# A change to a kernel

A Trainium2 kernel in raw Bass. Each change is traced through the code before it is run; then its result is given, and at the end why.

## The inputs

From the reference program:

~~~python
D_MODEL = 2048
BATCH = 1
SEQ = 256
DEPTH = 1
DEC_BATCH = 8
DEC_SEQ = 1
PAST_LEN = 2048
PAGE_SIZE = 128
N_META = 16
N_HEADS = 8
DK = D_MODEL // 16
DV = D_MODEL // N_HEADS
D_CONV = D_MODEL
CONV_W = 3
D_FF = 11 * D_MODEL // 4
CHUNK = 128
EPS = 1e-6
D_IN_PROJ = 4 * D_CONV + 2 * N_HEADS * DK + 3 * N_HEADS * DV + 2 * N_HEADS
kernel_name = 'hybrid_shortconv_mlstm_decoder_step'
_drawn_inputs = setup_inputs
def setup_inputs(seed: int = 0) -> dict:
    key = jax.random.key(seed)
    ks = jax.random.split(key, 20)
    def nrm(k, shape, scale):
        return jax.random.normal(k, shape, jnp.float32) * scale
    return {
        'x_prompt': nrm(ks[0], (BATCH, SEQ, D_MODEL), 1.0),
        'x_sample': nrm(ks[1], (DEC_BATCH, DEC_SEQ, D_MODEL), 1.0),
        'state_mlstm_C': nrm(ks[2], (DEPTH, DEC_BATCH, N_HEADS, DK, DV), DK ** -0.5),
        'state_mlstm_n': nrm(ks[3], (DEPTH, DEC_BATCH, N_HEADS, DK), DK ** -0.5),
        'state_mlstm_m': nrm(ks[4], (DEPTH, DEC_BATCH, N_HEADS), 1.0),
        'state_shortconv': nrm(ks[5], (DEPTH, DEC_BATCH, CONV_W - 1, D_CONV), 0.5),
        'state_ffnconv': nrm(ks[6], (DEPTH, DEC_BATCH, CONV_W - 1, 2 * D_FF), 0.5),
        'meta_tokens': nrm(ks[7], (N_META, D_MODEL), 1.0),
        'norm1_g': 1.0 + nrm(ks[8], (DEPTH, D_MODEL), 0.02),
        'w_in': nrm(ks[9], (DEPTH, D_MODEL, D_IN_PROJ), D_MODEL ** -0.5),
        'b_if': jnp.concatenate([nrm(ks[10], (DEPTH, N_HEADS), 0.1),
                                 3.0 + nrm(ks[11], (DEPTH, N_HEADS), 0.5)], axis=-1),
        'w_shortconv': nrm(ks[12], (DEPTH, CONV_W, D_CONV), CONV_W ** -0.5),
        'w_out': nrm(ks[13], (DEPTH, D_MODEL, D_MODEL), D_MODEL ** -0.5),
        'norm2_g': 1.0 + nrm(ks[14], (DEPTH, D_MODEL), 0.02),
        'w_up': nrm(ks[15], (DEPTH, D_MODEL, 2 * D_FF), D_MODEL ** -0.5),
        'w_ffconv': nrm(ks[16], (DEPTH, CONV_W, 2 * D_FF), CONV_W ** -0.5),
        'w_down': nrm(ks[17], (DEPTH, D_FF, D_MODEL), D_FF ** -0.5),
        'norm_f_g': 1.0 + nrm(ks[18], (D_MODEL,), 0.02),
    }
def setup_inputs(seed=0):
    import zlib
    import numpy as np
    out = dict(_drawn_inputs(seed))
    spreads = {}
    factors = {'norm2_g': 2.904, 'norm_f_g': 2.826}
    for name, (base, spread) in spreads.items():
        noise = np.random.default_rng([zlib.crc32(name.encode()), seed]).standard_normal(out[name].shape)
        drawn = base * np.exp(spread * noise) if base else spread * noise
        out[name] = __import__('jax').numpy.asarray(drawn.astype(out[name].dtype))
    for name, factor in factors.items():
        out[name] = (out[name] * factor).astype(out[name].dtype)
    return out
~~~

## The kernel

This version passes the check below. Parts that the changes do not touch are left out, as marked.

~~~python
import numpy as np
import concourse.bass as bass
from concourse import mybir
from contextlib import ExitStack
def hybrid_decoder_step(nc, ins, outs, scratch_rows, scratch_v, scratch_q):
    f32, f32r = mybir.dt.float32, mybir.dt.float32r
    ALU, ACT = mybir.AluOpType, mybir.ActivationFunctionType
    (x_prompt, x_sample, state_C, state_n, state_m, state_sconv, state_fconv, meta, norm1_g,
     w_in, b_if, w_sconv, w_out, norm2_g, w_up, w_fconv, w_down, norm_f_g) = ins
    (y_prompt, y_sample, p_C, p_n, p_m, p_sconv, p_fconv,
     s_C, s_n, s_m, s_sconv, s_fconv) = outs
    P = 128
    D = w_in.shape[1]
# ... lines 14 to 16 left out
    H = state_C.shape[2]
    DK, DV = state_C.shape[3], state_C.shape[4]
# ... lines 19 to 21 left out
    KT = D // P
    FT = DFF // P
    TP = NMETA + SEQ
    NT = TP + NS
    CW = w_sconv.shape[1]
    C0 = NMETA - 2 * (CW - 1)
    M0 = NMETA - (CW - 1)
    NCU = NT - C0
    NM = NT - M0
    PM = TP - M0
    NF = NT - NMETA
    T2 = TP - 2 * P
    TL = NT - 2 * P
    NLAST = CW - 1 + NS
    OU, OC, OB = 0, D, 2 * D
    OQ = 3 * D
    OK = OQ + H * DK
    OV = OK + H * DK
# ... lines 40 to 43 left out
    GS = P // NS
    JG = DK // GS
    QC = DV + 8
    PB = 6 * KT + CW * 2 * FT + 8
    KU = 8
    RING = 4
# ... lines 50 to 63 left out
    Q1, Q2 = P - M0, 2 * P - M0
    W1 = PM
    W2 = W1 + PM - Q1
    WG = W2 + T2
# ... lines 68 to 73 stand in the diff
            return ctx.enter_context(nc.sbuf_tensor(name, shape, dt))
        def sem(name):
            return ctx.enter_context(nc.semaphore(name))
        xres = sb("xres", [P, KT, NT])
        xh = sb("xh", [P, KT, NT], f32r)
        xl = sb("xl", [P, KT, NT], f32r)
        w_raw = sb("w_raw", [P, RING, KU * P])
        w_hi = sb("w_hi", [P, RING, KU * P], f32r)
        w_lo = sb("w_lo", [P, RING, KU * P], f32r)
        ident = sb("ident", [P, P])
        ones = sb("ones", [P, P])
        vecs = sb("vecs", [P, 6 * KT + CW * 2 * FT])
        rbc = sb("rbc", [P, NT])
# ... lines 87 to 102 left out
        cursor = [0]
        def at(name, shape, dt=f32):
            size = int(np.prod(shape[1:])) * 4
            size = (size + 31) // 32 * 32
            t = nc.alloc_sbuf_tensor_at(name, shape, dt, offset=base + cursor[0])
            cursor[0] += size
            assert cursor[0] <= REGION, (name, cursor[0])
            return t
        mh = at("mh", [P, KT, NM], f32r)
        ml = at("ml", [P, KT, NM], f32r)
        c_st = at("c_st", [P, NS, DV])
        sample_0 = cursor[0]
        vg = at("vg", [P, DV])
        qkd_g = at("qkd_g", [P, 3 * JG])
        sacc = at("sacc", [P, 2, DV])
        qkd24 = at("qkd24", [3 * NS, DK])
        qkd = at("qkd", [P, NS, 3])
        kv = at("kv", [P, 2, DV])
        assert cursor[0] <= sample_0 + NS * DV * 4
# ... lines 122 to 130 stand in the diff
        arg = at("arg", [P, WN])
        wx_0 = cursor[0]
        p_lo = at("p_lo", [P, NM], f32r)
        cursor[0] = wx_0
# ... lines 135 to 141 left out
        pc = at("pc", [P, DV + 1])
        v24 = at("v24", [3 * NS, DV])
# ... lines 144 to 159 left out
        cursor[0] = 0
        x_tok = at("x_tok", [P, 3, D])
        var_rows = at("var_rows", [6 * KT, P])
# ... lines 163 to 170 stand in the diff
        ssq = at("ssq", [P, 3])
        rms = at("rms", [P, 3])
        msq = at("msq", [P, 3])
        rtok = at("rtok", [P, 3])
        assert cursor[0] <= 2 * KT * NM * 4
        cursor[0] = 2 * KT * NM * 4
# ... lines 177 to 179 left out
        gw = at("gw", [P, KT, 2 * H])
        gex = at("gex", [GR, NT])
        assert cursor[0] <= 2 * KT * NM * 4 + 2 * NS * DV * 4
        cursor[0] = 2 * KT * NM * 4 + 2 * NS * DV * 4 + 22 * 1024
        sq_junk = at("sq_junk", [P, D])
        cursor[0] = 2 * KT * NM * 4 + 2 * NS * DV * 4 + 30 * 1024
        diag = at("diag", [P, 3, P])
        gz = at("gz", [GR, NT])
        gabs = at("gabs", [GR, NT])
# ... lines 189 to 199 left out
        cursor[0] = 2 * KT * NM * 4
# ... lines 201 to 218 left out
        cursor[0] = 0
        hl = at("hl", [P, FC, NF], f32r)
        cursor[0] = hh_b
        hh = at("hh", [P, FC, NF], f32r)
        yt = at("yt", [P, 2, D])
        cursor[0] = FC * NF * 4
        ys = at("ys", [NS, D])
        cursor[0] = cursor_co
        uo = at("uo", [2 * FT, NLAST, P])
        bank = [ctx.enter_context(nc.psum_tensor(f"strip{i}", [P, 512], f32)) for i in range(RING)]
        aux = [ctx.enter_context(nc.psum_tensor(f"aux{i}", [P, 512], f32)) for i in range(4)]
        unit_landed = [sem(f"unit_landed{i}") for i in range(RING)]
        hi_done = sem("hi_done")
        lo_done = sem("lo_done")
        unit_used = sem("unit_used")
        evacuated = sem("evacuated")
        norm_in, params_in, states_in, gates_in = sem("norm_in"), sem("params_in"), sem("states_in"), sem("gates_in")
        x_in = [sem(f"x_in{q}") for q in range(4)]
        ends_in = sem("ends_in")
        first_lo, mp_done, bias_done = sem("first_lo"), sem("mp_done"), sem("bias_done")
# ... lines 239 to 241 left out
        x_turned, x_copied, x_kept, xh_done, xl_done = (
            sem("x_turned"), sem("x_copied"), sem("x_kept"), sem("xh_done"), sem("xl_done"))
        gw_split, gz_done, scale_done, msq_clear, bias_in = (
            sem("gw_split"), sem("gz_done"), sem("scale_done"), sem("msq_clear"), sem("bias_in"))
        ssq_done, ms_done, rms_done, rtok_done, diag_done = (
            sem("ssq_done"), sem("ms_done"), sem("rms_done"), sem("rtok_done"), sem("diag_done"))
        r_spread, r_done = sem("r_spread"), sem("r_done")
        f_turned, g_step, g_act = sem("f_turned"), sem("g_step"), sem("g_act")
# ... lines 250 to 252 left out
        c_first_in = sem("c_first_in")
        c_in, c_stored, vs_stored, vb_in, pc_stored = (
            sem("c_in"), sem("c_stored"), sem("vs_stored"), sem("vb_in"), sem("pc_stored"))
# ... lines 256 to 265 left out
        dec_done, kv_ready, c_updated, sacc_step = sem("dec_done"), sem("kv_ready"), sem("c_updated"), sem("sacc_step")
# ... lines 267 to 275 left out
            sem("fconv_step"), sem("sig_f"), sem("gg_done"), sem("hid_done"), sem("hid_split"))
        x3_step, y_turned, y_copied, ssqf_done, rf_step, rf_root, y_done, y1_done = (
            sem("x3_step"), sem("y_turned"), sem("y_copied"), sem("ssqf_done"), sem("rf_step"),
# ... lines 279 to 285 stand in the diff
        def out_of(s):
            return s + 1 + RING
        def col(c, j):
            return vecs[:, bass.ds(c * KT + j, 1)]
        @block.sync
        def _(sp):
# ... lines 292 to 294 left out
            sp.sem_inc(lo_done, RING)
            def load_x(q):
                for j, a, b, src in x_t:
                    c = slice(q * D // 4, (q + 1) * D // 4)
                    sp.dma_start(x_tok[a:b, j, c], src[:, c]).then_inc(x_in[q], 16)
            def load(u, slot, src, kk):
                sp.wait_ge(lo_done, u + 1)
                sp.dma_start(w_raw[:, slot, 0:kk * P].rearrange("p (k n) -> p k n", k=kk),
                             src).then_inc(unit_landed[slot], 16)
            w_in_v = w_in[0].rearrange("(k p) n -> p k n", p=P)
# ... lines 305 to 307 left out
            def load_strip(u, i, view, c):
                for h in range(2):
                    load(u + h, (i + h) % RING, view[:, h * KU:(h + 1) * KU, bass.ds(c, P)], KU)
            def front(n):
                for s, c in enumerate((OQ + n * DK, OK + n * DK, OV + n * DV, OV + n * DV + P)):
                    load_strip(n * HEAD_U + 2 * s, 2 * s, w_in_v, c)
# ... lines 314 to 329 stand in the diff
                sp.dma_start(var_rows[3 * KT:6 * KT, :], w_sconv[0].rearrange("c (j p) -> (c j) p", p=P))\
                 .then_inc(params_in, 16)
                sp.dma_start(wf_rows[:, :, :], w_fconv[0].rearrange("c (f p) -> f c p", p=P)).then_inc(params_in, 16)
                sp.wait_ge(const_done, 6)
                sp.dma_start(sc_rows[:, :, :], state_sconv[0].rearrange("b t (j p) -> (b t j) p", p=P)
                            .rearrange("(h r) p -> r h p", h=2)).then_inc(states_in, 16)
                sp.dma_start(n_rows[:, :], state_n[0].rearrange("b h k -> (b h) k")).then_inc(states_in, 16)
# ... lines 337 to 344 stand in the diff
                        load_strip(n * HEAD_U + 8 + 12 * jj + 2 * s, 2 * s, w_in_v, n * DV + o + jj * P)
            first_front()
            with sp.Fori(0, H - 1) as n:
# ... lines 348 to 350 left out
            with sp.Fori(0, KT // 4) as i:
                for q in range(4):
                    load_strip(i * 8 + (U_B + 2 * q), 2 * q, w_out_v, i * (4 * P) + q * P)
            for c in range(CH):
                u0 = U_C + c * U_CH
                with sp.Fori(1, FC // 2 + 1) as i:
# ... lines 357 to 366 left out
            for i, (t, h) in enumerate(((0, 0), (0, 1), (0, 2), (1, 2), (0, 3))):
                c = slice(h * D // 4, (h + 1) * D // 4)
                sp.wait_ge(y_done, i + 1)
                sp.dma_start(y_prompt[0, t * P:(t + 1) * P, c], yt[:, t, c]).then_inc(stored, 16)
            sp.wait_ge(y_done, 6)
            sp.dma_start(y_sample[:, 0, :], ys[:, :]).then_inc(stored, 16)
        @block.gpsimd
        def _(g):
            g.memset(ident[:, :], 0.0).then_inc(const_done, 1)
            g.memset(ones[:, :], 1.0).then_inc(const_done, 1)
            g.wait_ge(const_done, 2)
            g.affine_select(out=ident[:, :], in_=ident[:, :], compare_op=ALU.not_equal, fill=1.0,
                            base=0, pattern=[[-1, P]], channel_multiplier=1).then_inc(const_done, 1)
            g.memset(acc[:, :], 0.0).then_inc(const_done, 1)
            g.memset(msq[:, :], 1.0).then_inc(msq_clear, 1)
# ... lines 382 to 409 stand in the diff
            g.memset(arg[:, :], 0.0).then_inc(const_done, 1)
            g.memset(pt[:, :], 0.0).then_inc(const_done, 1)
            g.memset(v_tok[:, 0:2, :], 1.0).then_inc(const_done, 1)
# ... lines 413 to 415 left out
            g.memset(v_tok[0:T2, 2, DV:DV + 1], 1.0).then_inc(const_done, 1)
            for c0, q0, s0, nr, nq in ((0, M0, 0, P, PM), (W1, P, P, P, PM - Q1), (W2, 2 * P, 2 * P, T2, T2)):
                g.affine_select(out=mask[0:nr, c0:c0 + nq], in_=mask[0:nr, c0:c0 + nq], compare_op=ALU.is_ge,
# ... lines 419 to 422 left out
            def spread(lo, n):
# ... lines 424 to 428 left out
            g.tensor_tensor(pre_s[:, :, :], pre_s[:, :, :], ts, ALU.add).then_inc(pre_step, 1)
            def conv_state():
# ... lines 431 to 437 left out
                g.tensor_tensor(pre_f[:, :, :], pre_f[:, :, :], tmp_f[:, :, :], ALU.add).then_inc(pre_step, 1)
            dec = rb[:, R_DEC:R_DEC + NS]
            def back(n, first=False):
# ... lines 441 to 453 left out
                g.tensor_tensor(qkd[:, :, 1], k_t[:, TP:NT], wsc[:, :], ALU.mult).then_inc(qkd_done, 1)
# ... lines 455 to 458 left out
                g.tensor_tensor(sn[:, :], sn[:, :], qkd[:, :, 1], ALU.add).then_inc(sn_done, 1)
# ... lines 460 to 465 left out
                for jj in range(2):
# ... lines 467 to 470 left out
                    if jj == 0:
                        ps = n * PST
                        g.wait_ge(p_done, n + 1)
                        g.tensor_tensor(wx[:, Q1:PM], pt[:, Q1:PM], pt[:, W1:W2], ALU.add).then_inc(psum_step, 1)
# ... lines 475 to 477 left out
                        g.tensor_tensor(wx[:, Q2:PM], wx[:, Q2:PM], pt[:, W2:WG], ALU.add).then_inc(psum_step, 1)
                        g.wait_ge(psum_step, ps + 4)
                        g.tensor_tensor(p_hi[:, :], wx[:, 0:NM], ones[:, 0:1].broadcast_to([P, NM]), ALU.mult).then_inc(psum_step, 1)
# ... lines 481 to 501 stand in the diff
                    g.tensor_tensor(a_gated[:, :], bs[:, :], cv[:, :], ALU.mult).then_inc(a_done, 1)
                    g.wait_ge(a_done, j + 1)
                    g.wait_ge(sig_a, j + 1)
# ... lines 505 to 509 left out
                    g.wait_ge(h_step, n * HST + HST)
                    g.wait_ge(hs_step, n + 1)
                    g.tensor_tensor(so[:, :], so[:, :], h_t[:, jj, :], ALU.mult).then_inc(b_done, 1)
                    g.wait_ge(ag_done, j + 1)
# ... lines 514 to 519 stand in the diff
            with g.Fori(0, KT) as m:
                g.wait_ge(sq_done, m + 2)
                g.wait_ge(acc_done, m + 1)
                g.tensor_tensor(acc[:, :], acc[:, :], sqs[:, :], ALU.add).then_inc(acc_done, 1)
# ... lines 524 to 533 left out
            with g.Fori(KT, 2 * KT - 1) as m:
                g.wait_ge(sq_done, m + 2)
                g.wait_ge(acc_done, m + 1)
                g.tensor_tensor(acc[:, 0:NF], acc[:, 0:NF], sqs[:, 0:NF], ALU.add).then_inc(acc_done, 1)
        @block.scalar
        def _(act):
            def split_hi(u, slot, n16):
                act.wait_ge(unit_landed[slot], n16)
                act.wait_ge(unit_used, u + 1)
                act.activation(w_hi[:, slot, :], w_raw[:, slot, :], ACT.Copy).then_inc(hi_done, 1)
            def step(n, per, base_u, i):
                u4 = n * per + (base_u + i + RING)
                split_hi(u4, i % RING, n * (16 * per // RING) + 16 * ((base_u + i) // RING + 2))
            act.dma_start(var_rows[0:KT, :], norm1_g[0].rearrange("(j p) -> j p", p=P)).then_inc(norm_in, 16)
            act.dma_start(x_tok[0:NMETA, 0, :], meta).then_inc(ends_in, 16)
            act.dma_start(x_tok[T2:TL, 2, :], x_sample[:, 0, :]).then_inc(ends_in, 16)
            act.wait_ge(norm_turned, 1)
            act.activation(vecs[:, 0:KT], aux[0][:, 0:KT], ACT.Copy).then_inc(copied, 1)
# ... lines 552 to 564 stand in the diff
                    act.wait_ge(ssq_done, j)
                act.activation(sq_junk[0:r, :], x_tok[0:r, j, :], ACT.Square, accum_out=ssq[0:r, j:j + 1])\
                 .then_inc(ssq_done, 1)
            act.wait_ge(const_done, 5)
            act.activation(scale_t[:, :], ones[:, 0:NS], ACT.Copy, scale=KSCALE).then_inc(scale_done, 1)
            act.wait_ge(ends_in, 16 * 2)
            for q in range(4):
                act.wait_ge(x_in[q], 16 * 3)
            for j in range(3):
                squares(j)
            state_C_v = state_C[0].rearrange("b h (g j) v -> h g b (j v)", j=JG)
            s_C_v = s_C[0].rearrange("b h (g j) v -> h g b (j v)", j=JG)
# ... lines 577 to 583 stand in the diff
                        act.wait_ge(params_turned, 1)
                        act.activation(vecs[:, KT:], aux[0][:, KT:6 * KT + CW * 2 * FT], ACT.Copy).then_inc(copied, 1)
                        act.activation(b_col[:, :], aux[0][0:GR, PB:PB + 1], ACT.Copy).then_inc(bias_done, 1)
                        act.activation(mp[:, :], aux[0][0:H, PB + 8:PB + 8 + NS], ACT.Copy).then_inc(mp_done, 1)
# ... lines 588 to 596 stand in the diff
                            act.wait_ge(f_turned, 2 + t)
                            act.activation(fct[:, :, :, :].rearrange("p b t f -> p (b t f)")[:, 512 * t:512 * t + 512],
                                           aux[2 + t][:, :], ACT.Copy).then_inc(copied, 1)
                        act.wait_ge(f_turned, 4)
                        act.activation(fct[:, :, :, :].rearrange("p b t f -> p (b t f)")[:, 1024:11 * P],
                                       aux[0][:, 0:3 * P], ACT.Copy).then_inc(copied, 1)
                    if first and i == 6:
# ... lines 604 to 607 left out
                    if not first and i == 2:
                        act.wait_ge(c_updated, n * (JG // 2))
                        act.wait_ge(c_stored, n * 16)
                        act.dma_start(c_st[:, :, :].rearrange("p j v -> p (j v)"), state_C_v[n]).then_inc(c_in, 16)
# ... lines 612 to 626 left out
            def back(n, first=False, last=False):
                j0 = n * 2
                s0 = n * 16
                for i in range(8, HEAD_U):
                    step(n, HEAD_U, 0, i)
                    if i == 9:
# ... lines 633 to 635 left out
                        act.activation(v24[:, :], aux[2][0:T2 + NS, 2 * P:2 * P + DV], ACT.Copy).then_inc(vs_done, 1)
                        if not first:
                            act.wait_ge(qkd_turned, n + 1)
                            act.activation(qkd24[:, :], aux[3][0:3 * NS, QC:QC + P], ACT.Copy).then_inc(vs_done, 1)
# ... lines 640 to 643 left out
                        for t in range(2):
                            act.activation(kg[:, t, :], aux[2][:, t * P:(t + 1) * P], ACT.Copy, scale=g3[:, t:t + 1])
                        act.activation(v_tok[0:T2, 2, 0:DV], aux[2][0:T2, 2 * P:2 * P + DV], ACT.Copy)
                        act.activation(kg[0:T2, 2, :], aux[3][0:T2, 0:P], ACT.Copy, scale=g3[0:T2, 2:3])\
                         .then_inc(kv_done, 1)
                        if first:
                            store_v(n)
                    if i == 11 and first:
                        act.wait_ge(qkd_turned, n + 1)
                        act.activation(qkd24[:, :], aux[3][0:3 * NS, QC:QC + P], ACT.Copy).then_inc(vs_done, 1)
                        store_q(n)
                    if i == (12 if first else 11):
                        act.wait_ge(vs_stored, n * 32 + 32)
                        if first:
# ... lines 658 to 663 stand in the diff
                        act.activation(pc[:, :], aux[3][:, 0:DV + 1], ACT.Copy).then_inc(pc_done, 1)
                        act.wait_ge(pc_done, n + 1)
                        act.dma_start(p_C[0, 0].rearrange("h k v -> h k v")[n], pc[:, 0:DV]).then_inc(pc_stored, 16)
                    for jj in range(2):
# ... lines 668 to 676 left out
                    if i == 22:
                        act.wait_ge(c_updated, n * (JG // 2) + JG // 2)
                        act.dma_start(s_C_v[n], c_st[:, :, :].rearrange("p j v -> p (j v)")).then_inc(c_stored, 16)
# ... lines 680 to 692 left out
            def square_into(m, src):
                act.wait_ge(acc_done, m + 1)
                act.activation(sqs[:, 0:src.shape[1]], src, ACT.Square).then_inc(sq_done, 1)
# ... lines 696 to 765 left out
            for i, h in enumerate((0, 1, 3)):
# ... lines 767 to 769 left out
                src = yt[:, 1, c] if h < 3 else aux[1][:, :]
                act.activation(yt[:, 1, c], src, ACT.Copy, scale=rf[:, 1:2]).then_inc(y1_done, 1)
# ... lines 772 to 775 left out
            act.wait_ge(moved, 16 * 2)
            act.wait_ge(stored, 16 * (2 + 4 + 4 + 1))
        @block.vector
        def _(v):
            def split_lo(u, slot):
                v.wait_ge(hi_done, u + 1)
                v.tensor_tensor(w_lo[:, slot, :], w_raw[:, slot, :], w_hi[:, slot, :].bitcast(f32),
                                ALU.subtract).then_inc(lo_done, 1)
            def step(n, per, base_u, i):
                split_lo(n * per + (base_u + i + RING), i % RING)
            def take(u, b, out, c0, width):
                v.wait_ge(unit_used, used(u))
                v.tensor_tensor(out, bank[b][:, 0:width], rbc[:, c0:c0 + width], ALU.mult).then_inc(evacuated, 1)
            def refine(r, c, root, mean, out, done, d0):
                v.reciprocal(out[0:r, c], root[0:r, c]).then_inc(done, 1)
                v.wait_ge(done, d0 + 1)
                v.tensor_tensor(root[0:r, c], out[0:r, c], out[0:r, c], ALU.mult).then_inc(done, 1)
                v.wait_ge(done, d0 + 2)
                v.scalar_tensor_tensor(out=root[0:r, c], in0=root[0:r, c], scalar=-0.5, in1=mean[0:r, c],
                                       op0=ALU.mult, op1=ALU.mult).then_inc(done, 1)
                v.wait_ge(done, d0 + 3)
                v.scalar_tensor_tensor(out=out[0:r, c], in0=root[0:r, c], scalar=1.5, in1=out[0:r, c],
                                       op0=ALU.add, op1=ALU.mult).then_inc(done, 1)
            v.sem_inc(evacuated, RING)
            v.wait_ge(const_done, 3)
            v.tensor_reduce(sel[:, :], ident[:, :].rearrange("p (g b) -> p b g", b=NS), mybir.AxisListType.X, ALU.add)\
# ... lines 802 to 846 stand in the diff
                    if first and i == 4:
                        v.wait_ge(g_act, 1)
                        v.tensor_scalar(gex[GF:GR, :], gex[GF:GR, :], 1.0, None, ALU.add).then_inc(g_step, 1)
                        v.wait_ge(g_act, 2)
                        v.scalar_tensor_tensor(out=lf[:, :], in0=gz[GF:GR, :], scalar=0.0, in1=gabs[GF:GR, :],
                                               op0=ALU.min, op1=ALU.subtract).then_inc(s_step, 1)
                        v.wait_ge(s_step, 1)
                        v.tensor_tensor_scan(bcum[:, :], ones_row[:, :], lf[:, 0:TP], 0.0, ALU.mult, ALU.add)\
                         .then_inc(s_step, 1)
                        v.wait_ge(s_step, 2)
                        v.tensor_tensor(a_row[:, :], ig[:, 0:TP], bcum[:, :], ALU.subtract).then_inc(s_step, 1)
# ... lines 858 to 861 left out
                        v.tensor_tensor(lf_m[:, :], lf[:, TP:NT], mp[:, :], ALU.add).then_inc(s_step, 1)
                        v.wait_ge(s_step, 5)
                        v.tensor_scalar(rows[:, 0:PM], a_max[:, M0:TP], -1.0, None, ALU.mult).then_inc(s_step, 1)
                        v.tensor_tensor(m_row[:, :], bcum[:, :], a_max[:, :], ALU.add).then_inc(s_step, 1)
                        v.tensor_tensor(m_last[:, 0:NS], lf_m[:, :], ig[:, TP:NT], ALU.max).then_inc(s_step, 1)
# ... lines 867 to 889 left out
            def back(n):
# ... lines 891 to 893 left out
                last = {9: (us, C0, NCU), 11: (cgs, C0, NCU), 13: (bs, M0, NM), 15: (ga, M0, NM), 17: (go, M0, NM),
                        19: (gb, M0, NM)}
                for i in range(8, HEAD_U):
                    k = 8 + (i - 8) % 12
                    if k in last:
                        out, c0, width = last[k]
# ... lines 900 to 931 left out
                    if 15 <= i < 19:
                        jp = i - 15
# ... lines 934 to 1080 left out
            for j, b in enumerate((aux[3], bank[0], bank[1])):
                r = P if j < 2 else NS
                v.tensor_scalar(rfm[0:r, j:j + 1], b[0:r, 0:1], 1.0 / D, EPS, ALU.mult, ALU.add).then_inc(rf_step, 1)
# ... lines 1084 to 1096 left out
        def _(pe):
            def turn(out, in_, k):
                return pe.transpose(out, in_, ident[0:k, 0:k])
            pe.sem_inc(unit_used, RING)
            pe.wait_ge(const_done, 3)
            pe.wait_ge(const_done, 4)
            def warm(count):
                for _ in range(count):
                    pe.matmul(aux[1][:, 0:NM], ones[:, :], acc[:, :], start=True, stop=True)
            warm(5)
# ... lines 1107 to 1121 stand in the diff
                    if k % KU == 0:
                        pe.wait_ge(hi_done, 1 + s + 2 * (k // KU))
# ... lines 1124 to 1165 stand in the diff
            for t in range(CW):
                c = 6 * KT + t * 2 * FT
                turn(aux[0][:, c:c + 2 * FT], wf_rows[:, t, :], 2 * FT)
            pe.wait_ge(bias_in, 16 * 2)
            pe.wait_ge(states_in, 48)
            turn(aux[0][0:GR, PB:PB + 1], b_row[:, :], 1)
            turn(aux[0][0:H, PB + 8:PB + 8 + NS], m_rows[:, :], NS).then_inc(params_turned, 1)
            for t in range(2):
                turn(aux[2][:, t * P:(t + 1) * P], sc_rows[:, t, :], P)
            turn(aux[2][:, 2 * P:2 * P + NS * H], n_rows[:, :], NS * H).then_inc(f_turned, 1)
            def unit(u, slot, b, k0, kk, rh, rl, c0, c1, first, last, waits=(), frees=1):
                pe.wait_ge(hi_done, u + 1)
                for k in range(kk):
                    for at_k, sm, value in waits:
                        if at_k == k:
                            pe.wait_ge(sm, value)
# ... lines 1182 to 1185 left out
                pe.wait_ge(lo_done, u + 1 + RING)
                for k in range(kk):
                    w = slice(k * P, (k + 1) * P)
                    mm = pe.matmul(bank[b][:, 0:c1 - c0], w_lo[:, slot, w], rh[:, k0 + k, c0:c1],
                                   start=False, stop=(last and k == kk - 1))
                if frees:
                    mm.then_inc(unit_used, frees)
            def strip(s, u, i, b, rh, rl, c0, c1, need=(), between=None):
                for h in range(2):
                    if h == 1 and between is not None:
                        between()
                    waits = [(k - h * KU, sm, x) for k, sm, x in need if k // KU == h]
# ... lines 1198 to 1205 left out
            def spread_r():
                pe.wait_ge(diag_done, 3)
                for j in range(3):
                    r = P if j < 2 else TL
                    mm = pe.matmul(aux[3][:, j * P:j * P + r], ones[0:r, :], diag[0:r, j, 0:r], start=True, stop=True)
                mm.then_inc(r_spread, 1)
            def front(n, first=False):
                for s in range(4):
# ... lines 1214 to 1216 left out
                    if first and s == 2:
# ... lines 1218 to 1220 left out
                        for t in range(8):
                            mm = turn(aux[2 + t // 4][:, (t % 4) * P:(t % 4 + 1) * P], fc_rows[:, t, :], P)
                            if t % 4 == 3:
                                mm.then_inc(f_turned, 1)
                        for t in range(3):
                            mm = turn(aux[0][:, t * P:(t + 1) * P], fc_rows[:, 8 + t, :], P)
                        mm.then_inc(f_turned, 1)
                    if first and s == 3:
                        pe.wait_ge(r_done, 1)
                        pe.wait_ge(s_step, 3)
                        for j in range(3):
                            r = P if j < 2 else T2
                            mm = turn(aux[1][0:r, j * H:(j + 1) * H], a_row[:, j * P:j * P + r], H)
                        mm.then_inc(a_turned, 1)
            def back(n):
                for s in range(4, 16):
                    wide = (s - 4) % 6 < 2
                    mix_strip(n, s, C0 if wide else M0, NT)
                    if s == 4:
                        pe.wait_ge(evacuated, out_of(n * 16 + 3))
                        for c0, k0, nr, q0, nq in ((0, 0, P, 0, PM), (W1, P, P, Q1, PM - Q1), (W2, 2 * P, T2, Q2, T2)):
                            mm = pe.matmul(aux[0][0:nr, c0:c0 + nq], k_t[:, k0:k0 + nr], q_t[:, q0:q0 + nq],
# ... lines 1243 to 1260 left out
                    if s == 6:
# ... lines 1262 to 1267 left out
                        for t in range(3):
                            mm = pe.matmul(aux[3][:, 0:DV + 1], kg[:, t, :], v_tok[:, t, :], start=(t == 0), stop=(t == 2))
# ... lines 1270 to 1274 left out
                    if s == 10:
                        pe.wait_ge(sel_done, 1)
                        pe.wait_ge(sacc_step, (n + 1) * (JG + 1))
                        for w in range(2):
                            mm = pe.matmul(aux[0][:, PM + w * NS:PM + (w + 1) * NS], sacc[:, 0, w * P:(w + 1) * P],
# ... lines 1280 to 1346 left out
            for m in range(KT):
                free = (evacuated, s1 + m + 2) if m < RING - 1 else (x3_step, 2 * (m + 1 - RING) + 1)
                down_strip(1, m // 4, m % 4, hid_need if m == 0 else (), free)
                if m == 0:
                    pe.wait_ge(last_copied, 2)
                    for t in range(NLAST):
                        mm = turn(aux[t // 4][0:2 * FT, (t % 4) * P:(t % 4 + 1) * P], up_last[:, t, :], P)
# ... lines 1354 to 1357 left out
            def sums(squares, first, last):
                for j, b in enumerate((aux[3], bank[0], bank[1])):
                    r = P if j < 2 else NS
                    mm = pe.matmul(b[0:r, 0:1], squares[:, j * P:j * P + r], ones[:, 0:1], start=first, stop=last)
# ... lines 1362 to 1394 left out
~~~

## The check

Each version is built for the chip and then run in the instruction-level simulator with its race detector on. The run must end, and the outputs must be finite and agree with the reference within bounds. A version can fail by a data race, a semaphore race, a deadlock, NaN or inf, wrong values, a read of memory that it has not written, or a refusal by the build. The simulator fills memory that was never written with NaN and refuses most reads of bytes that still belong to an earlier tile. The race detector takes semaphore waits and drains, with what follows from them, as order. Queue order serves between TensorE's matmuls and transposes, except in the row-tile case below; on another engine it does not order a compute instruction's write after an earlier compute instruction's read, whatever the distance. It also counts as data races, when nothing orders them, two engines on one PSUM bank and 32-partition quadrant, reads included; two matmuls from different row tiles of one tiling mode into one bank and quadrant; and two Pool instructions in which different Q7 cores both read or both write the same 16 partitions, the cores being counted from each operand's start partition. A wait on an engine's compute instruction covers its earlier compute instructions. Most reads of SBUF or PSUM bytes last written under another tensor's name are refused, padding included.

## Change 1, to the kernel above

~~~diff
--- before.py
+++ after.py
@@ -68,6 +68,8 @@
     WN = WG + 3
     GF = 32
     GR = GF + H
+    GL = 2 * GF
+    GM = GL + GR
     ctx = ExitStack()
     with ctx:
         def sb(name, shape, dt=f32):
@@ -122,9 +124,14 @@
         cursor[0] = sample_0 + NS * DV * 4
         q_t = at("q_t", [P, NM])
         k_t = at("k_t", [P, NT])
+        v_0 = cursor[0]
+        gws = at("gws", [P, KT, GM], f32r)
+        gws_end = cursor[0]
+        cursor[0] = v_0
         v_t = at("v_t", [P, 2, NT])
         v_tok = at("v_tok", [P, 3, DV + 1])
         kg = at("kg", [P, 3, DK])
+        assert gws_end <= cursor[0]
         arg_0 = cursor[0]
         p_hi = at("p_hi", [P, NM], f32r)
         cursor[0] = arg_0
@@ -163,8 +170,6 @@
         wf_rows = at("wf_rows", [2 * FT, CW, P])
         sc_rows = at("sc_rows", [P, 2, P])
         n_rows = at("n_rows", [NS * H, P])
-        gwh = at("gwh", [P, KT, GR], f32r)
-        gwl = at("gwl", [P, KT, GR], f32r)
         b_col = at("b_col", [GR, 1])
         b_row = at("b_row", [1, GR])
         m_rows = at("m_rows", [NS, H])
@@ -279,7 +284,7 @@
             sem("rf_root"), sem("y_done"), sem("y1_done"))
         up_turned, up_copied = sem("up_turned"), sem("up_copied")
         last_stored, moved, stored = sem("last_stored"), sem("moved"), sem("stored")
-        x_bank = (bank[2], bank[3], aux[2], aux[3])
+        x_bank = (bank[2], bank[3], aux[2], aux[3], aux[0], aux[1])
         block = ctx.enter_context(nc.Block())
         def used(u):
             return u + 1 + RING
@@ -314,16 +319,21 @@
             def first_front():
                 def first_unit(s, h, c):
                     load(2 * s + h, 2 * s + h, w_in_v[:, h * KU:(h + 1) * KU, c:c + P], KU)
+                def third_unit(slot, c, h, done, value):
+                    sp.wait_ge(done, value)
+                    sp.dma_start(w_raw[:, slot, :].rearrange("p (k n) -> p k n", k=KU),
+                                 w_in_v[:, h * KU:(h + 1) * KU, c:c + P]).then_inc(unit_landed[slot], 16)
                 load_x(0)
                 first_unit(0, 0, OQ)
                 load_x(1)
                 first_unit(1, 0, OK)
                 load_x(2)
+                first_unit(0, 1, OQ)
                 load_x(3)
-                first_unit(0, 1, OQ)
                 first_unit(1, 1, OK)
                 sp.dma_start(gw[:, :, :], w_in[0].rearrange("(k p) n -> p k n", p=P)[:, :, OIF:OIF + 2 * H])\
                  .then_inc(gates_in, 16)
+                third_unit(0, OV, 0, first_lo, 1)
                 for c, src in ((1, norm2_g[0]), (2, norm_f_g)):
                     sp.dma_start(var_rows[c * KT:(c + 1) * KT, :], src.rearrange("(j p) -> j p", p=P))\
                      .then_inc(params_in, 16)
@@ -337,8 +347,9 @@
                 sp.dma_start(m_rows[:, :], state_m[0]).then_inc(states_in, 16)
                 for c in range(2):
                     sp.dma_start(b_row[:, c * GF:c * GF + H], b_if[:, c * H:(c + 1) * H]).then_inc(bias_in, 16)
-                for s, c in enumerate((OV, OV + P)):
-                    load_strip(2 * (s + 2), 2 * (s + 2), w_in_v, c)
+                third_unit(2, OV + P, 0, first_lo, 2)
+                third_unit(1, OV, 1, lo_done, RING + 2)
+                third_unit(3, OV + P, 1, lo_done, RING + 4)
             def back(n):
                 for jj in range(2):
                     for s, o in enumerate((OU, OC, OB, OGA, OO, OGB)):
@@ -382,28 +393,28 @@
             g.memset(b_row[:, :], 0.0).then_inc(const_done, 1)
             g.memset(a3[:, :, :], 0.0).then_inc(const_done, 1)
             g.memset(ones_row[:, :], 1.0).then_inc(const_done, 1)
-            g.memset(gwh[:, :, :].bitcast(f32), 0.0).then_inc(gw_split, 1)
-            g.memset(gwl[:, :, :].bitcast(f32), 0.0).then_inc(gw_split, 1)
+            g.memset(gws[:, :, :].bitcast(f32), 0.0).then_inc(gw_split, 1)
             for i, u in enumerate((0, 2)):
                 g.wait_ge(hi_done, i + 1)
                 g.tensor_tensor(w_lo[:, u, :], w_raw[:, u, :], w_hi[:, u, :].bitcast(f32), ALU.subtract)\
                  .then_inc(first_lo, 1)
+            g.wait_ge(hi_done, 3)
+            g.tensor_tensor(w_lo[:, 1, :], w_raw[:, 1, :], w_hi[:, 1, :].bitcast(f32), ALU.subtract)\
+             .then_inc(lo_done, 2)
             g.wait_ge(gates_in, 16)
-            g.wait_ge(gw_split, 2)
+            g.wait_ge(gw_split, 1)
             for c in (0, 1):
                 o = c * GF
-                g.tensor_scalar(gwh[:, :, o:o + H], gw[:, :, c * H:(c + 1) * H], 1.0, None, ALU.mult)\
+                g.tensor_scalar(gws[:, :, o:o + H], gw[:, :, c * H:(c + 1) * H], 1.0, None, ALU.mult)\
                  .then_inc(gw_split, 1)
-            g.wait_ge(gw_split, 4)
+            g.wait_ge(gw_split, 3)
             for c in (0, 1):
                 o = c * GF
-                g.tensor_tensor(gwl[:, :, o:o + H], gw[:, :, c * H:(c + 1) * H], gwh[:, :, o:o + H].bitcast(f32),
-                                ALU.subtract).then_inc(gw_split, 1)
+                g.tensor_tensor(gws[:, :, GL + o:GL + o + H], gw[:, :, c * H:(c + 1) * H],
+                                gws[:, :, o:o + H].bitcast(f32), ALU.subtract).then_inc(gw_split, 1)
             g.wait_ge(x_in[3], 16 * 3)
             g.dma_start(fc_rows[:, :, :], state_fconv[0].rearrange("b t (f p) -> (b t f) p", p=P)
                         .rearrange("(h r) p -> r h p", r=P)).then_inc(fconv_in, 16)
-            g.dma_start(s_sconv[0, :, 0, :], state_sconv[0, :, 1, :]).then_inc(moved, 16)
-            g.dma_start(s_fconv[0, :, 0, :], state_fconv[0, :, 1, :]).then_inc(moved, 16)
             g.wait_ge(gz_done, 1)
             g.wait_ge(scale_done, 1)
             g.memset(mask[:, :], 1.0).then_inc(const_done, 1)
@@ -481,21 +492,16 @@
                         g.wait_ge(psum_step, ps + 5)
                         g.tensor_tensor(p_lo[:, :], wx[:, 0:NM], p_hi[:, :].bitcast(f32), ALU.subtract).then_inc(psum_step, 1)
                         g.wait_ge(vb_in, n * 32 + 32)
-                        if first:
-                            g.wait_ge(c_first_in, 16)
-                        else:
-                            g.wait_ge(c_in, n * 16)
-                        dec_p = qkd_g[:, 2 * JG:2 * JG + 1].unsqueeze(2).broadcast_to([P, 2, DV])
                         for jp in range(JG // 2):
                             kw_p = qkd_g[:, JG + 2 * jp:JG + 2 * jp + 2]
                             if jp > 0:
                                 g.wait_ge(c_updated, n * (JG // 2) + jp)
                             c_p = c_st[:, 2 * jp:2 * jp + 2, :]
-                            g.tensor_tensor(c_p, c_p, dec_p, ALU.mult).then_inc(dec_done, 1)
                             g.tensor_tensor(kv[:, :, :], vg[:, :].unsqueeze(1).broadcast_to([P, 2, DV]),
                                             kw_p.unsqueeze(2).broadcast_to([P, 2, DV]), ALU.mult).then_inc(kv_ready, 1)
                             g.wait_ge(kv_ready, n * (JG // 2) + (jp + 1))
-                            g.wait_ge(dec_done, n * (JG // 2) + (jp + 1))
+                            if jp == 0:
+                                g.wait_ge(dec_done, n + 1)
                             g.tensor_tensor(c_p, c_p, kv[:, :, :], ALU.add).then_inc(c_updated, 1)
                     g.wait_ge(evacuated, out_of(s + 2))
                     g.wait_ge(conv_step, j * 5 + 5)
@@ -514,6 +520,8 @@
                     g.wait_ge(b_done, j + 1)
                     g.tensor_tensor(mx[:, :], a_gated[:, :], so[:, :], ALU.add).then_inc(mixed, 1)
             back(0, first=True)
+            g.dma_start(s_sconv[0, :, 0, :], state_sconv[0, :, 1, :]).then_inc(moved, 16)
+            g.dma_start(s_fconv[0, :, 0, :], state_fconv[0, :, 1, :]).then_inc(moved, 16)
             with g.Fori(1, H) as n:
                 back(n)
             g.sem_inc(acc_done, 1)
@@ -552,13 +560,13 @@
             act.wait_ge(copied, 1)
             for k in range(KT):
                 act.wait_ge(x_turned, k + 1)
-                act.activation(xh[:, k, :], x_bank[k % 4][:, 0:NT], ACT.Copy, scale=vecs[:, k:k + 1])\
+                act.activation(xh[:, k, :], x_bank[k % 6][:, 0:NT], ACT.Copy, scale=vecs[:, k:k + 1])\
                  .then_inc(xh_done, 1)
                 if k % 2 == 1:
-                    act.activation(xres[:, k, :], x_bank[k % 4][:, 0:NT], ACT.Copy).then_inc(x_copied, 1)
+                    act.activation(xres[:, k, :], x_bank[k % 6][:, 0:NT], ACT.Copy).then_inc(x_copied, 1)
                 if k % 4 == 3:
-                    u = (0, 2, 1, 3)[k // 4]
-                    split_hi(u, u, 16)
+                    for u in ((0,), (2, 1), (3,), ())[k // 4]:
+                        split_hi(u, u, 16)
             def squares(j):
                 r = P if j < 2 else TL
                 if j > 0:
@@ -577,7 +585,7 @@
             def front(n, first=False):
                 for i in range(8):
                     step(n, HEAD_U, 0, i)
-                    if first and i == 1:
+                    if first and i == 0:
                         act.wait_ge(ms_done, 2)
                         act.activation(rms[:, :], msq[:, :], ACT.Sqrt).then_inc(rms_done, 1)
                     if first and i == 2:
@@ -588,9 +596,9 @@
                         act.wait_ge(f_turned, 1)
                         act.activation(scn[:, :], aux[2][:, 0:2 * P + NS * H], ACT.Copy).then_inc(copied, 1)
                     if first and i == 4:
-                        act.wait_ge(g_step, 3)
+                        act.wait_ge(g_step, 5)
                         act.activation(gex[GF:GR, :], gabs[GF:GR, :], ACT.Exp).then_inc(g_act, 1)
-                        act.wait_ge(g_step, 4)
+                        act.wait_ge(g_step, 6)
                         act.activation(gabs[GF:GR, :], gex[GF:GR, :], ACT.Ln).then_inc(g_act, 1)
                     if first and i == 6:
                         for t in range(2):
@@ -658,6 +666,14 @@
                             act.wait_ge(pre_step, 6)
                         act.dma_start(qkd_g[:, :], scratch_q_r[n]).then_inc(vb_in, 16)
                         act.dma_start(vg[:, :], scratch_v_r[n]).then_inc(vb_in, 16)
+                    if i == (14 if first else 13):
+                        act.wait_ge(vb_in, n * 32 + 32)
+                        if first:
+                            act.wait_ge(c_first_in, 16)
+                        else:
+                            act.wait_ge(c_in, n * 16)
+                        act.activation(c_st[:, :, :], c_st[:, :, :], ACT.Copy, scale=qkd_g[:, 2 * JG:2 * JG + 1])\
+                           .then_inc(dec_done, 1)
                     if i == 14:
                         act.wait_ge(pc_stored, n * 16)
                         act.wait_ge(cn_done, n + 1)
@@ -802,45 +818,52 @@
              .then_inc(sel_done, 1)
             for k in range(KT):
                 v.wait_ge(xh_done, k + 1)
-                if k % 2 == 0:
-                    v.tensor_copy(xres[:, k, :], x_bank[k % 4][:, 0:NT]).then_inc(x_kept, 1)
-                    v.wait_ge(x_kept, k // 2 + 1)
-                else:
+                if k % 2 == 1:
                     v.wait_ge(x_copied, k // 2 + 1)
-                v.scalar_tensor_tensor(out=xl[:, k, :], in0=xres[:, k, :], scalar=vecs[:, k:k + 1],
+                src = x_bank[k % 6][:, 0:NT] if k % 2 == 0 else xres[:, k, :]
+                v.scalar_tensor_tensor(out=xl[:, k, :], in0=src, scalar=vecs[:, k:k + 1],
                                        in1=xh[:, k, :].bitcast(f32), op0=ALU.mult, op1=ALU.subtract)\
                                         .then_inc(xl_done, 1)
-            for i, u in enumerate((1, 3)):
-                v.wait_ge(first_lo, i + 1)
-                v.wait_ge(hi_done, i + 3)
-                v.tensor_tensor(w_lo[:, u, :], w_raw[:, u, :], w_hi[:, u, :].bitcast(f32), ALU.subtract)\
-                 .then_inc(lo_done, 2)
+                if k % 2 == 0:
+                    v.tensor_copy(xres[:, k, :], x_bank[k % 6][:, 0:NT]).then_inc(x_kept, 1)
+            v.wait_ge(hi_done, 4)
+            v.wait_ge(first_lo, 2)
+            v.wait_ge(lo_done, RING + 2)
+            v.tensor_tensor(w_lo[:, 3, :], w_raw[:, 3, :], w_hi[:, 3, :].bitcast(f32), ALU.subtract)\
+             .then_inc(lo_done, 2)
             v.wait_ge(ssq_done, 3)
             v.wait_ge(msq_clear, 1)
             v.tensor_scalar(msq[:, 0:2], ssq[:, 0:2], 1.0 / D, EPS, ALU.mult, ALU.add).then_inc(ms_done, 1)
             v.tensor_scalar(msq[0:TL, 2:3], ssq[0:TL, 2:3], 1.0 / D, EPS, ALU.mult, ALU.add).then_inc(ms_done, 1)
-            v.wait_ge(rms_done, 1)
-            refine(P, slice(0, 3), rms, msq, rtok, rtok_done, 0)
-            v.wait_ge(rtok_done, 4)
-            for j in range(3):
-                r = P if j < 2 else TL
-                v.tensor_scalar(diag[0:r, j, :], ident[0:r, :], rtok[0:r, j:j + 1], None, ALU.mult)\
-                 .then_inc(diag_done, 1)
+            def norm_rows():
+                v.wait_ge(rms_done, 1)
+                refine(P, slice(0, 3), rms, msq, rtok, rtok_done, 0)
+                v.wait_ge(rtok_done, 4)
+                for j in range(3):
+                    r = P if j < 2 else TL
+                    v.tensor_scalar(diag[0:r, j, :], ident[0:r, :], rtok[0:r, j:j + 1], None, ALU.mult)\
+                     .then_inc(diag_done, 1)
             def front(n, first=False):
                 u0 = n * HEAD_U
                 s0 = n * 16
                 for i in range(8):
                     step(n, HEAD_U, 0, i)
+                    if first and i == 0:
+                        norm_rows()
                     if first and i == 3:
+                        v.wait_ge(gz_done, 1)
+                        v.tensor_copy(gabs[:, :], aux[1][GL:GM, 0:NT]).then_inc(g_step, 1)
+                        v.wait_ge(g_step, 1)
+                        v.tensor_tensor(gz[:, :], aux[1][0:GR, 0:NT], gabs[:, :], ALU.add).then_inc(g_step, 1)
                         v.wait_ge(r_spread, 1)
                         v.tensor_copy(rbc[:, :], aux[3][:, 0:NT]).then_inc(r_done, 1)
                         v.wait_ge(r_done, 1)
-                        v.wait_ge(gz_done, 1)
-                        v.tensor_tensor(gz[:, :], aux[1][0:GR, 0:NT], rbc[0:GR, :], ALU.mult).then_inc(g_step, 1)
+                        v.wait_ge(g_step, 2)
+                        v.tensor_tensor(gz[:, :], gz[:, :], rbc[0:GR, :], ALU.mult).then_inc(g_step, 1)
                         v.wait_ge(bias_done, 1)
-                        v.wait_ge(g_step, 1)
+                        v.wait_ge(g_step, 3)
                         v.tensor_scalar(gz[:, :], gz[:, :], b_col[:, :], None, ALU.add).then_inc(g_step, 1)
-                        v.wait_ge(g_step, 2)
+                        v.wait_ge(g_step, 4)
                         v.scalar_tensor_tensor(out=gabs[GF:GR, :], in0=gz[GF:GR, :], scalar=-1.0, in1=gz[GF:GR, :],
                                                op0=ALU.mult, op1=ALU.min).then_inc(g_step, 1)
                         take(u0 + 1, 0, q_t[:, :], M0, NM)
@@ -1107,15 +1130,29 @@
             pe.wait_ge(norm_in, 16)
             turn(aux[0][:, 0:KT], var_rows[0:KT, :], KT).then_inc(norm_turned, 1)
             def turn_x(lo, hi):
-                for k in range(lo, hi):
-                    if k % 4 == 0:
-                        pe.wait_ge(x_in[k // 4], 16 * 3)
-                    if k >= 4:
-                        pe.wait_ge(xl_done, k - 3)
-                    for j in range(3):
-                        r = P if j < 2 else TL
-                        mm = turn(x_bank[k % 4][:, j * P:j * P + r], x_tok[0:r, j, k * P:(k + 1) * P], r)
-                    mm.then_inc(x_turned, 1)
+                pe.wait_ge(x_in[lo // 4], 16 * 3)
+                if lo > 0:
+                    free = hi - len(x_bank)
+                    pe.wait_ge(xl_done, free)
+                    pe.wait_ge(x_kept, (free + 1) // 2)
+                    pe.wait_ge(x_copied, free // 2)
+                def part(k, j):
+                    n = P if j < 2 else TL
+                    return turn(x_bank[k % 6][:, j * P:j * P + n], x_tok[0:n, j, k * P:(k + 1) * P], n)
+                if lo == 0:
+                    for k in range(lo, hi):
+                        part(k, 1)
+                    pe.wait_ge(ends_in, 16 * 2)
+                    for k in range(lo, hi):
+                        part(k, 0)
+                    for k in range(lo, hi):
+                        part(k, 2).then_inc(x_turned, 1)
+                else:
+                    for k in range(lo, hi):
+                        part(k, 2)
+                    for k in range(lo, hi):
+                        part(k, 0)
+                        part(k, 1).then_inc(x_turned, 1)
             def first_hi(s, lo, hi):
                 c0 = M0 if s == 0 else 0
                 for k in range(lo, hi):
@@ -1124,42 +1161,48 @@
                     pe.wait_ge(xl_done, k + 1)
                     w = slice(k % KU * P, (k % KU + 1) * P)
                     for t, xt in enumerate((xh, xl)):
-                        pe.matmul(bank[s][:, 0:NT - c0], w_hi[:, 2 * s + k // KU, w], xt[:, k, c0:NT],
-                                  start=(k == 0 and t == 0), stop=False)
-            def first_lo_part(s, h):
+                        mm = pe.matmul(bank[s][:, 0:NT - c0], w_hi[:, 2 * s + k // KU, w], xt[:, k, c0:NT],
+                                       start=(k == 0 and t == 0), stop=False)
+                return mm
+            def first_lo_part(s, lo, hi, last=False):
                 c0 = M0 if s == 0 else 0
+                h = lo // KU
                 if h == 0:
                     pe.wait_ge(first_lo, s + 1)
                 else:
                     pe.wait_ge(lo_done, RING + 2 * (s + 1))
-                for k in range(KU):
-                    mm = pe.matmul(bank[s][:, 0:NT - c0], w_lo[:, 2 * s + h, k * P:(k + 1) * P], xh[:, h * KU + k, c0:NT],
-                                   start=False, stop=(h == 1 and k == KU - 1))
+                for k in range(lo, hi):
+                    pe.wait_ge(xh_done, k + 1)
+                    mm = pe.matmul(bank[s][:, 0:NT - c0], w_lo[:, 2 * s + h, (k - h * KU) * P:(k - h * KU + 1) * P],
+                                   xh[:, k, c0:NT], start=False, stop=(last and k == KT - 1))
                 return mm
             def gates(lo, hi):
                 for k in range(lo, hi):
-                    for t, (wt, xt) in enumerate(((gwh, xh), (gwh, xl), (gwl, xh))):
-                        mm = pe.matmul(aux[1][0:GR, 0:NT], wt[:, k, :], xt[:, k, :], start=(k == 0 and t == 0),
-                                       stop=(k == KT - 1 and t == 2))
+                    for t, xt in enumerate((xh, xl)):
+                        mm = pe.matmul(aux[1][0:GM, 0:NT], gws[:, k, :], xt[:, k, :], start=(k == 0 and t == 0),
+                                       stop=(k == KT - 1 and t == 1))
                 return mm
-            pe.wait_ge(ends_in, 16 * 2)
-            for k in range(4):
-                turn_x(k, k + 1)
-                warm(1)
-            warm(3)
+            turn_x(0, 4)
+            warm(6)
             first_hi(0, 0, 4)
             turn_x(4, 8)
+            first_lo_part(0, 0, 4)
             first_hi(0, 4, 8)
-            first_lo_part(0, 0).then_inc(unit_used, 1)
+            first_lo_part(0, 4, 8).then_inc(unit_used, 1)
             first_hi(1, 0, 8)
             turn_x(8, 12)
-            first_lo_part(1, 0)
+            first_lo_part(1, 0, 8)
             turn_x(12, 16)
-            first_hi(0, 8, 16)
-            first_lo_part(0, 1).then_inc(unit_used, 2)
-            first_hi(1, 8, 16)
-            first_lo_part(1, 1).then_inc(unit_used, 1)
-            pe.wait_ge(gw_split, 6)
+            first_hi(0, 8, 12)
+            first_lo_part(0, 8, 12)
+            first_hi(1, 8, 12)
+            first_hi(0, 12, 16)
+            first_lo_part(0, 12, 16, True).then_inc(unit_used, 2)
+            first_hi(1, 12, 16)
+            first_lo_part(1, 8, 16, True).then_inc(unit_used, 1)
+            pe.wait_ge(x_kept, KT // 2)
+            pe.wait_ge(x_copied, KT // 2)
+            pe.wait_ge(gw_split, 5)
             gates(0, KT).then_inc(gz_done, 1)
             pe.wait_ge(params_in, 16 * 4)
             turn(aux[0][:, 0:6 * KT], var_rows[:, :], 6 * KT)
~~~

### Trace

1. Hunks in order.
 - Names GL=64, GM=104.
 - `gws` replaces `gwh`/`gwl` and is laid over `v_t`, `v_tok`, `kg`.
 - `x_bank` grows to six banks with aux[0], aux[1].
 - sync: x and unit loads reordered; `third_unit` replaces two `load_strip` calls.
 - gpsimd: one `gws` memset, slot 1 of `w_lo`, new `gw_split` counts; `moved` DMAs now follow back(0); the `c_st` decay is removed.
 - scalar: k % 6 banks, split order, the sqrt moved to i == 0, `g_step` 5/6, a new decay activation.
 - vector: xl before xres, slot 3 only, `norm_rows` after step 0, gate rows summed.
 - tensor: `turn_x`, `first_hi`, `first_lo_part` and `gates` restructured.

2. Space. NT=280, NM=266. `gws` takes 16*104*4 = 6656 bytes. `v_t` 2240 + `v_tok` 3084 padded to 3104 + `kg` 1536 = 6880, so `assert gws_end <= cursor[0]` holds. With the mh/ml area 34048 long, v_0 is 34048+16384+1088+1120 = 52640 and `gws` ends at 59296. `sq_junk` starts at 72960 and `diag` at 81152. Lines 189 to 199 may place more buffers, but their offsets are left out.

3. Can anything write under `gws` before `gates` ends? The `v_tok` memsets come after `g.wait_ge(gz_done, 1)`. Vector waits for `gz_done` at i == 3, ahead of its first V strip. `kg` copies come in back(0). The printed gpsimd memsets ahead of that wait name none of the three; only lines 413 to 415, after it, are unseen. The gz_done wait closes this.

4. Contents of `gws`. The memset makes `gw_split` 1, two roundings make 3, two subtractions make 5; the waits are 1, 3, and 5 on PE. Columns 0:8 and 32:40 hold hi, 64:72 and 96:104 hold lo, the rest zero. Rows 0:40 plus rows 64:104 give (hi+lo)*(xh+xl), which has one small product more than before. M=104 and 280 columns fit one bank.

5. Gate rows on vector. `tensor_copy(gabs, aux[1][GL:GM])` moves 40 rows from partition 64 to 0, both quadrant starts. The add then has one PSUM input and one SBUF input, as PSUM allows a VectorE instruction. `g_step` runs copy 1, add 2, multiply 3, bias 4, negative-abs 5. Exp waits 5; the gex add makes 6, which Ln waits for. `gabs` is rewritten only after g_step 4, which covers its read at 2. Does PE overwrite aux[1] too early? The next printed writer waits for `s_step` 3.

6. Bank reuse in `turn_x`.
 - lo=4: banks of k=4..7 are aux0, aux1, bank2, bank3; free=2. It waits xl_done 2, x_kept 1, x_copied 1, covering k=0 and k=1. The norm copy out of aux[0] preceded act's first xh, so xl_done 2 covers it. Warm matmuls on aux[1] are PE's own.
 - lo=8: reuses the banks of k=2..5; waits 6, 3, 3. Even k 0,2,4 and odd 1,3,5 are covered.
 - lo=12: reuses k=6..9; waits 10, 5, 5. The last x_kept covers k=8, the last x_copied k=9.
 Before `gates` both counts must be 8, so aux and strips are free.

7. Does swapping xl and xres on vector lose an order? For even k both operations read PSUM, and `x_kept` is now waited separately by PE. Odd k still waits `x_copied` before reading xres. ScalarE and VectorE share an even bank, but vector starts after `xh_done` k+1.

8. Are the transposes fed? part(k,1) needs only `x_in[0]` at 48; part(k,0) and part(k,2) for lo=0 come after `ends_in` 32. `x_turned` sits on the last part of each k in both branches, and MATMULs complete in program order, so it covers the other parts.

9. Splits. Act makes hi for 0; then 2, 1; then 3, after k=3, 7, 11. PE waits `1 + s + 2*(k//KU)`: s0 low 1 (slot 0), s1 low 2 (slot 2), s0 high 3 (slot 1), s1 high 4 (slot 3). They agree.

10. `lo_done`: sync 4, gpsimd +2 = 6, vector +2 = 8. Could vector's increment meet a wait of 6? It waits `lo_done` RING+2 itself, so no. Sync's wait of 4 at load(3) is met by its own earlier increment. PE waits 6 and 8. Step 0 then makes 9, what unit 4 and load(8) expect.

11. `third_unit`: slot 0 after first_lo 1, slot 2 after first_lo 2, slot 1 after 6, slot 3 after 8; each follows the subtraction that reads that `w_raw` slot. The second landing gives 32 = act's 16*2. Units 4 to 7 get OV h0, OV h1, OV+P h0, OV+P h1 in slots 0, 1, 2, 3, as `load_strip` gave.

12. Accumulation coverage. s=0: hi 0-4, 4-8, 8-12, 12-16 and lo likewise. s=1: hi 0-8, 8-12, 12-16; lo 0-8, 8-16. Only k=0, t=0 starts. `unit_used` goes 5, 7, 8: slot 0 is free at 5; slots 1 and 2 at 7, after first_lo_part(1,0,8) was issued; slot 3 at 8. `take` of q_t waits 6, met only by the increment to 7.

13. A cycle? Sync blocks at third_unit(0) ahead of the parameter loads. First_lo 1 needs slot 0, x quarter 0, ends and norm1, none behind that point. PE needs lo_done 8 only after issuing every x transpose. Vector's step 0 needs hi_done 5, from unit_used 5 and landing 32; act then waits ms_done 2, issued before vector's step 0. `norm_rows` follows with `rms_done`. No loop appears.

14. Decay on act. In-place activation over `c_st`, scale a [P,1] column of `qkd_g`; legal. It waits vb_in n*32+32 and c_first_in or c_in n*16. For n=0 it runs at i=14, after the i=12 DMA; for later n at 13, after 11. `dec_done` is n+1, waited before the first add; jp 1..3 follow in order.

15. Removing gpsimd's `c_in` wait: does kv's jp=0 write lose order after the previous head's last add? Act waits `c_updated` n*4 at front i == 2 and only later issues the vb_in DMAs, so gpsimd's `vb_in` wait carries it. The same chain orders the overwrite of `qkd_g` after act's scale read, through dec_done and the add. For n=0 the vb_in DMAs follow the earlier c_first_in issue.

16. `moved` DMAs touch only row 0 of DRAM outputs; act still waits 32 at the end. Hidden waits on `dec_done` or `g_step` cannot be checked.

17. No fault followed. The riskiest new access is `gws` over `v_t`/`v_tok`/`kg`, closed by `g.wait_ge(gz_done, 1)` and vector's same wait; next is the kv reuse, closed by `vb_in`. The forecast is a pass, with residual risk in unseen lines.

Verdict before the run: it passes the check (chance of passing: 82 in 100).

### Result

The version passed the check.

## Why change 1 passed

A near version failed with a data race:

~~~text
PsumBankConflict: PSUM bank conflict (core 0): DVE READ(strip3) and the earlier Activation READ(strip3) both use PSUM bank 3, partitions 0-31, and nothing orders them: the earlier instruction is Activation instruction #7 and engine DVE is only synchronized with Activation instructions through #6.
Prior Instruction I-1305 : ACT Activation out=[dt.float32@xres_set+280:[[4480, 128], [1, 280]]] in=[dt.float32@strip3_set:[[512, 128], [1, 280]], 0, 1, 0] func=ActivationFunctionType.Copy  update:S[x_copied]++1
[cut]
~~~

From that version to this one:

~~~diff
--- before.py
+++ after.py
@@ -819,5 +819,8 @@
             for k in range(KT):
                 v.wait_ge(xh_done, k + 1)
-                v.scalar_tensor_tensor(out=xl[:, k, :], in0=x_bank[k % 6][:, 0:NT], scalar=vecs[:, k:k + 1],
+                if k % 2 == 1:
+                    v.wait_ge(x_copied, k // 2 + 1)
+                src = x_bank[k % 6][:, 0:NT] if k % 2 == 0 else xres[:, k, :]
+                v.scalar_tensor_tensor(out=xl[:, k, :], in0=src, scalar=vecs[:, k:k + 1],
                                        in1=xh[:, k, :].bitcast(f32), op0=ALU.mult, op1=ALU.subtract)\
                                         .then_inc(xl_done, 1)
~~~

The easiest place to break is the odd-k hand-off. ScalarE reads the PSUM bank twice, once for `xh` and once for `xres[:, k, :]` with `x_copied`, while VectorE forms `xl`. Here VectorE executes `v.wait_ge(x_copied, k // 2 + 1)` and takes `src` from `xres`, so for odd k it does not touch that bank.

The near version had only `v.wait_ge(xh_done, k + 1)` and read `x_bank[k % 6]` for every k. Its message names the pair: VectorE's read of strip3 against the `xres` activation that updates `x_copied`, Activation #7, with DVE synchronised only through #6. `x_bank[1]` is `bank[3]`, and the activation writes at `xres_set+280`, one row of NT = 280, so the trip is k = 1; the Activation just before it, #6, is its `xh` activation.

For even k, ScalarE reads only once, before `xh_done`, and both bank reads after that are VectorE's. TensorE reuses a bank only after `xl_done`, `x_kept` and `x_copied`: 2/1/1, 6/3/3, then 10/5/5.

The deciding rule is that two engines may not use one PSUM bank and quadrant unordered, reads against reads included. The message enforces it, and the Trainium skill's PSUM page reports read-with-read collisions on trn2. The starting kernel used the same `x_copied` wait and `xres` source for odd k.

The trace in hindsight. The forecast was right. Step 7 decided it: "Odd k still waits `x_copied` before reading xres", with step 6's recounted reuse waits. Step 3's "only lines 413 to 415, after it, are unseen" is false: more left-out stretches follow that wait on gpsimd, two of them around `def spread(lo, n):` and others in `conv_state` and `back`; the `gz_done` wait precedes them all. Step 15's n = 0 sentence rests on left-out lines, since the issue of the `c_first_in` DMA is not printed; the printed closure is act's `c_first_in` wait before the decay, then gpsimd's `dec_done` wait. Step 17 ranks the `gws` overlay and `kv` reuse as riskiest, whereas the near failure lay in step 7's place. The pass settles, for the simulator, step 16's doubt about hidden waits and step 2's about hidden buffers.

To carry over. When a change moves a VectorE read onto or off a PSUM bank that ScalarE reads more than once, check that VectorE's wait covers ScalarE's last read of that bank, since read against read in one bank and quadrant also counts.
